# A change to a kernel

A Trainium2 kernel in raw Bass. Each change is traced through the code before it is run; then its result is given, and at the end why.

## The inputs

From the reference program:

~~~python
D_MODEL = 2048
BATCH = 1
SEQ = 256
DEPTH = 1
EPS = 1e-6
NSA_HEAD_DIM = 128
NSA_HEADS = D_MODEL // 256
NSA_KV_GROUPS = 2
NSA_HPG = NSA_HEADS // NSA_KV_GROUPS
NSA_WIDTH = NSA_HEADS * NSA_HEAD_DIM
NSA_KV_WIDTH = NSA_KV_GROUPS * NSA_HEAD_DIM
CMP_BLOCK = 32
CMP_STRIDE = 16
SLC_BLOCK = 64
SLC_TOPK = 16
WINDOW = 512
Q_BLOCK = 128
SEL_BIG = 1e6
RWKV_HEAD_DIM = 64
RWKV_HEADS = D_MODEL // 128
RWKV_WIDTH = RWKV_HEADS * RWKV_HEAD_DIM
W_RANK = 64
A_RANK = 64
G_RANK = 160
LNX_EPS = 64e-5
NSA_COLS = NSA_WIDTH + 6 * NSA_KV_WIDTH + 3 * NSA_HEADS
RWKV_COLS = 3 * RWKV_WIDTH + W_RANK + A_RANK + G_RANK
IN_COLS = NSA_COLS + RWKV_COLS
MIX_WIDTH = NSA_WIDTH + RWKV_WIDTH
MEM_TOKENS = 256
MEM_HEADS = 4
MEM_HEAD_DIM = D_MODEL // MEM_HEADS
N_GROUPS = 4
EXPERTS_PER_GROUP = 8
N_EXPERTS = N_GROUPS * EXPERTS_PER_GROUP
TOP_K_INNER = 2
EXPERT_FF = 256
kernel_name = "hymba_nsa_rwkv7_hiermoe_layer"
~~~

The reference program's inputs, by name, type and shape:

~~~text
x: float32 [1, 256, 2048]
mem: float32 [1, 256, 2048]
ln1_g: float32 [1, 2048]
w_in: float32 [1, 2048, 5944]
cmp_pos_k: float32 [1, 32, 128]
cmp_w1_k: float32 [1, 4096, 128]
cmp_w2_k: float32 [1, 128, 128]
cmp_pos_v: float32 [1, 32, 128]
cmp_w1_v: float32 [1, 4096, 128]
cmp_w2_v: float32 [1, 128, 128]
nsa_norm_g: float32 [1, 1024]
rwkv_mu: float32 [1, 3360]
rwkv_w0: float32 [1, 1024]
rwkv_w_up: float32 [1, 64, 1024]
rwkv_a0: float32 [1, 1024]
rwkv_a_up: float32 [1, 64, 1024]
rwkv_g_up: float32 [1, 160, 1024]
rwkv_k_k: float32 [1, 1024]
rwkv_k_a: float32 [1, 1024]
rwkv_r_k: float32 [1, 16, 64]
rwkv_lnx_g: float32 [1, 1024]
rwkv_lnx_b: float32 [1, 1024]
w_out: float32 [1, 2048, 2048]
ln_mem_g: float32 [1, 2048]
ln2_g: float32 [1, 2048]
wq_mem: float32 [1, 2048, 2048]
wk_mem: float32 [1, 2048, 2048]
wv_mem: float32 [1, 2048, 2048]
wo_mem: float32 [1, 2048, 2048]
ln3_g: float32 [1, 2048]
router_group_w: float32 [1, 2048, 4]
router_group_b: float32 [1, 4]
router_expert_w: float32 [1, 2048, 32]
router_expert_b: float32 [1, 32]
moe_w_gate: float32 [1, 32, 2048, 256]
moe_w_up: float32 [1, 32, 2048, 256]
moe_w_down: float32 [1, 32, 256, 2048]
lnf_g: float32 [2048]
~~~

## The kernel

This version passes the check below. Parts that the changes do not touch are left out, as marked.

~~~python
from contextlib import ExitStack
import concourse.bass as bass
from concourse import mybir
F32 = mybir.dt.float32
F32R = mybir.dt.float32r
I32 = mybir.dt.int32
ALU = mybir.AluOpType
ACT = mybir.ActivationFunctionType
AX = mybir.AxisListType
P = 128
T, D = 256, 2048
NT = T // P
NC = D // P
# ... lines 14 to 20 left out
CH = 64
# ... lines 22 to 27 left out
NGR, EPG, NE, FF = 4, 8, 32, 256
CAP = P
# ... lines 30 to 35 left out
BIG = -1e30
class Progress:
    def __init__(self, sem, steps):
        self.sem, self.steps, self.n = sem, list(steps), 0
        self.value = {k: i + 1 for i, k in enumerate(self.steps)}
        assert len(self.value) == len(self.steps)
    def at(self, key):
        return self.sem, self.value[key]
    def mark(self, key):
        assert self.steps[self.n] == key, (self.steps[self.n], key)
        self.n += 1
        return self.sem, 1
def decoder_layer(nc, x_in, mem, ln1_g, w_in, cmp_pos_k, cmp_w1_k, cmp_w2_k, cmp_pos_v, cmp_w1_v,
# ... lines 49 to 53 left out
    with ctx:
        def sem(name):
            return ctx.enter_context(nc.semaphore(name))
        ARENA = 52992
        FIXED = 25280
        arenas = [ctx.enter_context(nc.sbuf_tensor("arena_fixed", [P, FIXED], F32)),
                  ctx.enter_context(nc.sbuf_tensor("arena_phases", [P, ARENA - FIXED], F32))]
# ... lines 61 to 81 left out
        UN = NC * UC
# ... lines 83 to 88 left out
        ident = fixed.take(P)
# ... lines 90 to 131 left out
        X = r1.take(2, 2, 4, CH)
        AM = r1.take(2, 4, CH)
        Ps = r1.take(2, 4, CH)
        S = r1.take(2, 2, CH)
# ... lines 136 to 138 left out
        r1.at = blk_at
# ... lines 140 to 195 left out
        hs = (over("gathered_hi", hT_at, 2, NC, P), over("gathered_lo", ARENA - UN, 2, NC, P))
        r5 = Region(x_end, ARENA - UN)
        rw, rb, lnp = r5.take(NC, 36), r5.take(36), r5.take(NC)
        r5.at = -(-r5.at // 8) * 8
# ... lines 200 to 207 left out
        G = take_over("gather_onehots", NT, 2 * P)
        Gt = take_over("scatter_onehots", NT, P)
        wcol, wc1 = r5.take(2 * EPG), r5.take(1)
# ... lines 211 to 230 left out
        gd_, ge, geq, goh = (r5.take(2, NGR) for _ in range(4))
        rmax, rtop, pg, m2, e2, w1_, w2_ = (r5.take(2) for _ in range(7))
        d8, eq8, o1, o2, c8 = (r5.take(2, EPG) for _ in range(5))
        rtmp = r5.take(2, NE)
        comb = r5.take(2, NE + EPG)
        posm = r5.take(2, NGR + 1)
        wtie = r5.take(EPG)
        otmp = r5.take(4)
        oflag, kval, otmp4 = (r5.take(NGR) for _ in range(3))
        osum = r5.take(3)
        lgT = r5.take(T)
        ioti = small_i[:, 0:P]
        count_i = ctx.enter_context(nc.sbuf_tensor("visit_counts", [P, 4], I32))
# ... lines 244 to 253 left out
        bank = [ctx.enter_context(nc.psum_tensor(f"bank{i}", [P, 512], F32)) for i in range(8)]
        def b2(i, n=2):
            return bank[i][:, :].rearrange("p (a b) -> p a b", a=n)
# ... lines 257 to 319 left out
        pe_proj = Progress(sem("pe_projected"), proj)
        act_proj = Progress(sem("act_projection_copied"), proj + mem_units)
        pool_c = Progress(sem("pool_constants"), ["warm", "clear", "ident", "masks", "nsa", "moe"])
        pe_c = Progress(sem("pe_params"), ["prm"])
        dve_c = Progress(sem("dve_params"), ["prm", "mixm", "gds"])
        act_c = Progress(sem("act_params"), ["tm"])
        LV = range(1, 6)
        pe_rw = Progress(sem("pe_rwkv"), [
# ... lines 328 to 334 left out
        act_rw = Progress(sem("act_rwkv"), [
# ... lines 336 to 339 left out
        dve_rw = Progress(sem("dve_rwkv"), [
# ... lines 341 to 347 left out
        pool_rw = Progress(sem("pool_rwkv"), [
# ... lines 349 to 355 left out
        act_n = Progress(sem("act_norm"), [k for n in NORMS + ("nf",) for k in ([] if n in SUMMED else [(n, "sq")]) + [(n, "sqrt")]])
        dve_n = Progress(sem("dve_norm"), [k for n in NORMS for k in
# ... lines 358 to 360 left out
        act_mh = Progress(sem("mem_hi"), range(8))
        dve_ml = Progress(sem("mem_lo"), range(8))
        pe_n = Progress(sem("pe_norm"), [(n, f) for n in NORMS for f in range(fills[n])])
        HT = [(h, tt) for h in range(NH) for tt in range(NT)]
        NHT = len(HT)
        pe_a = Progress(sem("pe_nsa"), ["h", "sum", "kv"] + [
# ... lines 367 to 369 left out
        dve_a = Progress(sem("dve_nsa"), ["cube", "gelu", "kcmp"] + [
            k for i in range(NHT + 1) for k in
            ([("m", i)] if i < NHT else []) + ([("p", i - 1)] if i > 0 else [])])
        act_a = Progress(sem("act_nsa"), ["hcw", "hc", "th"] + [
# ... lines 374 to 376 left out
        pool_a = Progress(sem("pool_nsa"), ["blk"])
# ... lines 378 to 384 left out
        pe_m = Progress(sem("pe_mem"), [k for w, h in MEM_ORDER
                                        for k in ([(w, h, 0), (w, h, 1)] if w == "s" else [(w, h)])])
        dve_m = Progress(sem("dve_mem"), [k for h in range(MH) for k in
                                          [("m", h, 0), ("m", h, 1), ("p", h, 0), ("p", h, 1)]])
        act_m = Progress(sem("act_mem"), [k for w, h in MEM_ORDER
                                          for k in ([("e", h, 0), ("e", h, 1)] if w == "s" else [(w, h)])])
        def score_bank(h, tt):
            return bank[2 - 2 * (h % 2) + tt]
        def turned_bank(h):
            return bank[4 + 3 * (h % 2)]
# ... lines 395 to 401 stand in the diff
        BH = 6
        def half_unit(E, off):
            return off if E is None else BH * E + 4 + off
        def loads_of(E, off):
            return 1 if E is None else E + (2 if off < 4 else 1)
        pe_cm = sem("moe_weights_gathered")
        pe_hs, act_hs, dve_hs = sem("moe_gathered"), sem("moe_gathered_hi"), sem("moe_gathered_lo")
        act_th, dve_h1, dve_hid = sem("moe_tanh"), sem("moe_hidden_1"), sem("moe_hidden")
        pe_gt, dve_gt = sem("moe_onehots_transposed"), sem("moe_onehots_copied")
        pe_trh, act_tT, dve_tT = sem("moe_hidden_transposed"), sem("moe_hidden_hi"), sem("moe_hidden_lo")
        act_os, dve_os = sem("moe_down_hi"), sem("moe_down_lo")
# ... lines 413 to 418 stand in the diff
            key = units[u][0]
            if key == "x":
                return pe_n.at(("n1", 7))
            if key == "mem":
# ... lines 423 to 449 left out
        def bc(ap, *shape):
            return ap.broadcast_to([ap.shape[0], *shape])
        def flat(ap):
            return ap.rearrange("p a b -> p (a b)")
        block = ctx.enter_context(nc.Block())
        @block.sync
        def _(sp):
# ... lines 457 to 479 left out
            sp.wait_ge(*pool_c.at("clear"))
# ... lines 481 to 580 left out
            sp.wait_ge(*dve_r.at("ovi"))
            nov = sp.value_load(count_i[0:1, 0:1], min_val=0, max_val=1)
# ... lines 583 to 601 left out
        def _(pe):
# ... lines 603 to 647 left out
            pe.wait_ge(*pool_c.at("ident"))
            pe.transpose(bank[2][:, 0:P], tA[:, 0, 0:P], ident)
            pe.transpose(bank[2][:, P:2 * P], tB[:, 0, 0:P], ident).then_inc(*pe_c.mark("prm"))
            pe.wait_ge(*dve_n.at(("n1", "diag")))
            for f in range(8):
                norm_transpose("n1", f, x_slot, dg, lambda i: dve_n.at(("n1", "out", i)))
            pe.wait_ge(*dve_n.at(("n1", "out", 7)))
# ... lines 655 to 657 left out
            for g in range(NGRP):
# ... lines 659 to 691 left out
                for tt in range(NT):
# ... lines 693 to 700 left out
                    mm.then_inc(*pe_rw.mark(("G", g, tt)))
# ... lines 702 to 709 left out
                for lv in LV:
                    if lv == 1:
                        pe.wait_ge(*dve_rw.at(("G", g, 1)))
                        pe.wait_ge(*pool_rw.at(("AM", g, 1, 1)))
                    else:
                        pe.wait_ge(*pool_rw.at(("AM", g, lv)))
                        pe.wait_ge(*dve_rw.at(("X", g, lv - 1, 0)))
# ... lines 717 to 723 left out
                    if lv > 1:
                        pe.wait_ge(*dve_rw.at(("X", g, lv - 1, 1)))
                    if lv < 5:
# ... lines 727 to 730 left out
                        mm.then_inc(*pe_rw.mark(("X", g, lv, 0)))
# ... lines 732 to 735 left out
                    mm.then_inc(*pe_rw.mark(("X", g, lv, 1)))
# ... lines 737 to 756 left out
                for c in range(NCH):
# ... lines 758 to 761 left out
                    else:
                        pe.wait_ge(*dve_rw.at(("X", g, 5, 1)))
# ... lines 764 to 901 left out
            def nsa_transposes(i):
# ... lines 903 to 911 left out
                pe.transpose(bank[6][0:NCMP, 0:P], p_[:, 2 * T:2 * T + NCMP], ident).then_inc(*pe_a.mark(("t", i)))
# ... lines 913 to 1004 left out
            for what, h in MEM_ORDER:
                if what == "s":
                    memory_scores(h)
                elif what == "t":
# ... lines 1009 to 1020 left out
                if f in (3, 5, 7):
                    logits(2 * f - 6)
            logits(12).then_inc(*pe_r.mark("flat"))
            pe.wait_ge(*act_r.at("flat"))
# ... lines 1025 to 1031 stand in the diff
              .then_inc(*pe_r.mark("pos"))
# ... lines 1033 to 1056 stand in the diff
            def onehots(n, b):
                for tt in range(NT):
                    g = n % 2 * P
                    mm = pe.transpose(bank[b][:, 2 * P + tt * P:3 * P + tt * P], G[:, tt, g:g + P].bitcast(F32), ident)
                mm.then_inc(pe_gt, 1)
            def scatter(m, q):
                for f in (2 * q, 2 * q + 1):
# ... lines 1064 to 1066 left out
                    if not isinstance(m, int) or m or f >= 2:
                        pe.wait_ge(dve_sc, 8 * m + f - 1)
# ... lines 1069 to 1071 left out
                    mm.then_inc(pe_sc, 1)
            def split_ready(E, off):
                n = half_unit(E, off)
                pe.wait_ge(dve_lo, n + 1)
# ... lines 1076 to 1082 stand in the diff
                        mm = pe.matmul(bank[parity][:, :], hs[a][:, group % 2, NC // 4 * off + c, :],
                                       sl[:, b, c * 2 * FF:(c + 1) * 2 * FF], start=off + c + k == 0,
                                       stop=off == 3 and c == NC // 4 - 1 and k == 2)
                mm.then_inc(pe_hu, 1)
            def hidden_transposes(E, b):
                pe.wait_ge(dve_hid, E + 1)
                for j in range(2):
                    mm = pe.transpose(bank[b][:, j * P:j * P + P], hid[:, j * P:j * P + P], ident)
                mm.then_inc(pe_trh, 1)
            def down(E, start, stop, tail=False):
                pe.wait_ge(dve_tT, E + 1)
                for f in range(2):
                    off = f if tail else 4 + f
                    split_ready(E, off)
                    sl = spl[(4 + off) % SPLITS]
# ... lines 1098 to 1102 left out
            def body(E, parity, group, start=False, stop=False, fresh=False):
                gate_up(E, 0, parity, group, fresh)
                gate_up(E, 1, parity, group, fresh)
                hidden_transposes(E, 1 - parity)
                gate_up(E, 2, parity, group, fresh)
                gate_up(E, 3, parity, group, fresh)
                down(E, start, stop)
            def first_body(n):
                E = n * EPG
                gate_up(E, 0, 1, n)
                if n:
                    scatter(n - 1, 0)
                gate_up(E, 1, 1, n)
# ... lines 1116 to 1120 left out
                gate_up(E, 2, 1, n)
                if n:
                    scatter(n - 1, 2)
                gate_up(E, 3, 1, n)
# ... lines 1125 to 1128 left out
            def group(n):
                if n:
                    if n % 2 == 0:
                        gather(n // 2)
                    body(n * EPG - 1, 0, n, stop=True, fresh=n % 2 == 0)
                first_body(n)
                with pe.Fori(0, EPG // 2 - 1) as j:
# ... lines 1136 to 1147 stand in the diff
                group(NGR)
            last = nov * EPG + (NE - 1)
            hidden_transposes(last, 1)
            down(last, False, True, tail=True)
            for q in range(4):
                scatter(nov + (NGR - 1), q)
        @block.scalar
        def _(act):
            act_self_ = Chain(act, act_self)
            A = nc.scalar.activation
            def root(name):
                act.wait_ge(*dve_n.at((name, "var")))
                A(rms_s, rms_r, ACT.Sqrt).then_inc(*act_n.mark((name, "sqrt")))
            def sumsq(name, src, n, junk):
                for tt in range(NT):
                    ins = A(junk, src[:, tt, 0:n], ACT.Square, accum_out=rms_s[:, tt:tt + 1])
# ... lines 1164 to 1194 left out
            act.wait_ge(*pool_c.at("warm"))
# ... lines 1196 to 1199 left out
            ins.then_inc(*act_n.mark(("n1", "sq")))
            root("n1")
            act.wait_ge(*pool_c.at("masks"))
# ... lines 1203 to 1208 left out
            A(gds[0:32, 1, :], z[0:32, 3, :], ACT.Tanh, scale=0.5).then_inc(*act_c.mark("tm"))
# ... lines 1210 to 1220 left out
            for g in range(NGRP):
# ... lines 1222 to 1237 left out
                act.wait_ge(*dve_rw.at(("D", g)))
# ... lines 1239 to 1244 left out
                A(flat(tG), flat(tG), ACT.Sqrt).then_inc(*act_rw.mark(("sq1", g)))
# ... lines 1246 to 1264 left out
                for c in range(NCH):
                    act.wait_ge(*pe_rw.at(("Z", g, c)))
                    nc.scalar.copy(flat(Zs), bank[2][:, 0:P]).then_inc(*act_rw.mark(("Zs", g, c)))
# ... lines 1268 to 1272 left out
                nc.scalar.copy(flat(tA), bank[7][:, :]).then_inc(*act_rw.mark(("ys", g)))
# ... lines 1274 to 1276 left out
                A(flat(tG), flat(tG), ACT.Sqrt).then_inc(*act_rw.mark(("sq2", g)))
# ... lines 1278 to 1295 left out
            def mem_out(n):
# ... lines 1297 to 1299 left out
                nc.scalar.copy(dst, b2((len(proj) + n) % 2)).then_inc(*act_proj.mark(mem_units[n]))
# ... lines 1301 to 1315 left out
            nc.scalar.copy(flat(hc), bank[2][:, P:P + 64]).then_inc(*act_a.mark("hc"))
# ... lines 1317 to 1413 left out
            for what, h in MEM_ORDER:
                if what == "s":
                    for tt in range(NT):
# ... lines 1417 to 1419 left out
                        A(mp[:, h % 2, tt, :], score_bank(h, tt)[:, 0:T], ACT.Exp, bias=mst[:, h % 2, tt, 1:2],
                          scale=MHD ** -0.5, accum_out=mst[:, h % 2, tt, 2:3]).then_inc(*act_m.mark(("e", h, tt)))
                elif what == "t":
# ... lines 1423 to 1425 left out
                    nc.scalar.copy(flat(mpT[:, h % 2]), turned_bank(h)[:, :]).then_inc(*act_m.mark(("t", h)))
                else:
                    act.wait_ge(*pe_m.at(("o", h)))
                    for j in range(2):
                        ins = nc.scalar.copy(over_concat[:, 4 * h + 2 * j:4 * h + 2 * j + 2, :], b2(output_banks(h)[j]))
# ... lines 1431 to 1436 left out
            ready(ACT.Exp, 3)
            act.wait_ge(*dve_n.at(("n3", "diag")))
            for tt in range(NT):
                A(h3[0][:, tt, :].rearrange("q (c p) -> q c p", p=P), by_partition(x[:, tt, :]), ACT.Copy,
                  scale=rms_r[:, tt:tt + 1]).then_inc(*act_r.mark(("h3hi", tt)))
            def gathered(k):
                for f in range(8):
# ... lines 1444 to 1450 stand in the diff
                n = half_unit(E, off)
                j, hf = divmod(off + 4 * tail, 2)
                if hf == 0 and tail:
                    act.wait_ge(moe_full[0], 32 * (E + 1) + 16)
                elif hf == 0:
                    act.wait_ge(moe_full[j], (16 if j == 2 else 32) * loads_of(E, off))
                if E is not None or off >= SPLITS:
                    act.wait_ge(pe_hu, n + 1 - SPLITS)
                i = (off if E is None else 4 + off) % SPLITS
                nc.scalar.copy(split_half(i, 0, j), raw_half(j, hf, tail)).then_inc(act_hi, 1)
            for off in range(SPLITS):
                weights(None, off)
            act.wait_ge(*pe_r.at("flat"))
# ... lines 1464 to 1471 stand in the diff
            def hidden(E, b):
                act.wait_ge(pe_trh, E + 1)
                nc.scalar.copy(tTs[0][:, :, :], b2(b, 4)[:, 0:2, :]).then_inc(act_tT, 1)
# ... lines 1475 to 1480 left out
            def body(E, parity, first=0):
                for off in range(first, 4):
                    weights(E, off)
# ... lines 1484 to 1487 left out
            def first_body(n):
                E = n * EPG
# ... lines 1490 to 1506 left out
            def group(n):
                if n:
                    E = n * EPG - 1
                    if n % 2 == 0:
                        weights(E, 0)
                        weights(E, 1)
                        gathered(n // 2)
                    body(E, 0, first=0 if n % 2 else 2)
                first_body(n)
                with act.Fori(0, EPG // 2 - 1) as j:
                    for k in range(2):
                        body(n * EPG + 2 * j + 1 + k, k)
            gathered(0)
# ... lines 1520 to 1525 stand in the diff
            with act.If(nov > 0):
                group(NGR)
            last = nov * EPG + (NE - 1)
# ... lines 1529 to 1531 left out
            A(warmed[:, 0:2], warm, ACT.Sqrt)
            last_group = nov + (NGR - 1)
            done = half_unit(last, 2)
            def final_squares(f0, f1):
                for f in range(f0, f1):
                    q, tt = divmod(f, 2)
                    act.wait_ge(dve_sc, last_group * 8 + f + 1)
                    A(slot(1)[:, f * 512:f * 512 + 512], x[:, tt, q * 512:q * 512 + 512], ACT.Square,
# ... lines 1540 to 1548 left out
        def _(dve):
            link = Chain(dve, dve_self)
            V = nc.vector
            def rms(name, n):
                if name in SUMMED:
                    dve.wait_ge(squared, SUMMED[name])
                    link(V.tensor_reduce(rms_s, rms_p[:, :, 0:4] if name == "nf" else rms_p, AX.X, ALU.add))
# ... lines 1556 to 1559 left out
                link(V.reciprocal(rms_r, rms_s))
            def diagonals(name, n):
                rms(name, n)
                for tt in range(NT):
                    ins = V.tensor_scalar(dg[:, tt, :], ident, rms_r[:, tt:tt + 1], None, ALU.mult)
                ins.then_inc(*dve_n.mark((name, "diag")))
            def normed_out(name, f, gcol):
                tt, c4 = part(f)
                dve.wait_ge(*pe_n.at((name, f)))
                g_ = prm[:, gcol + 4 * c4:gcol + 4 * c4 + 4].unsqueeze(2)
                V.tensor_tensor(hT[:, 4 * c4:4 * c4 + 4, tt * P:tt * P + P], b2(4 + f % 4, 4), bc(g_, 4, P), ALU.mult)\
                    .then_inc(*dve_n.mark((name, "out", f)))
            def normed_lo(f, gain, dst, hi):
                tt, c4 = part(f)
                o = slice(tt * P, tt * P + P)
                for j in range(4):
                    c = 4 * c4 + j
                    ins = V.scalar_tensor_tensor(out=dst(c)[:, o], in0=bank[4 + f % 4][:, j * P:j * P + P], scalar=col(gain + c),
                                                 in1=hi(c)[:, o].bitcast(F32), op0=ALU.mult, op1=ALU.subtract)
                return ins
            dve.wait_ge(*pe_c.at("prm"))
            link(V.tensor_copy(prm, bank[2][:, 0:2 * P]))
            V.tensor_scalar(prm2[:, 0:16], prm[:, c_w0:c_w0 + 16], 0.5, None, ALU.mult)
            link(V.tensor_scalar(prm2[:, 16:24], prm[:, c_ka:c_ka + 8], -1.0, 1.0, ALU.mult, ALU.add))
            V.tensor_copy(prm2[:, 24:25], prm2[:, 23:24])\
                .then_inc(*dve_c.mark("prm"))
            diagonals("n1", D)
            for f in range(8):
                normed_out("n1", f, c_ln1)
            def shift_mix(dst, i, n, rows, mucol, tmp):
                link(V.tensor_tensor(tmp[0:rows, 0:n], zraw[0:rows, i:i + n, 0:T], zraw[0:rows, i:i + n, 1:T + 1],
                                     ALU.subtract))
                for j in range(n):
                    ins = V.scalar_tensor_tensor(out=dst[j], in0=tmp[0:rows, j, :], scalar=prm[0:rows, mucol + j:mucol + j + 1],
# ... lines 1594 to 1604 left out
            dve.wait_ge(*pool_c.at("masks"))
            for g in range(NGRP):
# ... lines 1607 to 1627 left out
                V.tensor_tensor(tA, tD, tA, ALU.subtract).then_inc(*dve_rw.mark(("D", g)))
                dve.wait_ge(*pe_rw.at(("ss", g)))
                V.tensor_scalar(flat(tG), bank[4][:, :], 1e-24, None, ALU.max).then_inc(*dve_rw.mark(("ssm", g)))
# ... lines 1631 to 1650 left out
                V.tensor_tensor(tI, b2(6), zv, ALU.mult).then_inc(*dve_rw.mark(("tI", g)))
# ... lines 1652 to 1654 left out
                for tt in range(NT):
                    dve.wait_ge(*pe_rw.at(("G", g, tt)))
                    masked(AB[:, tt], 2 + 2 * tt)
                    link(V.tensor_tensor(X[:, 0, tt], b2(5 + 2 * tt, 8)[:, 0:4, :], bc(M0.unsqueeze(1), 4, CH), ALU.mult))
                    V.tensor_tensor(X[:, 0, tt], X[:, 0, tt], bc(id64.unsqueeze(1), 4, CH), ALU.add)\
                        .then_inc(*dve_rw.mark(("G", g, tt)))
# ... lines 1661 to 1664 left out
                for lv in LV:
                    for i in range(2):
                        if lv == 5 and i == 0:
                            continue
                        dve.wait_ge(*pe_rw.at(("X", g, lv, i)))
                        if lv > 1:
                            dve.wait_ge(*dve_rw.at(("X", g, lv - 1, i)))
# ... lines 1672 to 1674 left out
                        V.tensor_tensor(o, o, bank[5 + 2 * i][:, :], ALU.add).then_inc(*dve_rw.mark(("X", g, lv, i)))
                for c in range(NCH):
                    dve.wait_ge(*pe_rw.at(("U", g, c)))
                    V.tensor_copy(flat(Us), bank[3][:, 0:P]).then_inc(*dve_rw.mark(("Us", g, c)))
# ... lines 1679 to 1735 left out
            V.tensor_copy(flat(vcmp)[0:NCMP], bank[3][0:NCMP, P:3 * P]).then_inc(*dve_a.mark("kcmp"))
# ... lines 1737 to 1741 left out
            dve.wait_ge(*pool_c.at("nsa"))
# ... lines 1743 to 1854 left out
            def h3_low(k):
                tt, cs = k // 2, slice(k % 2 * (NC // 2), k % 2 * (NC // 2) + NC // 2)
                if k % 2 == 0:
                    dve.wait_ge(*act_r.at(("h3hi", tt)))
# ... lines 1859 to 1866 left out
            h3_low(3).then_inc(*dve_r.mark("h3lo"))
            def weights(E, off, tail=False):
                j, hf = divmod(off + 4 * tail, 2)
                i = (off if E is None else 4 + off) % SPLITS
                dve.wait_ge(act_hi, half_unit(E, off) + 1)
                V.tensor_tensor(split_half(i, 1, j), raw_half(j, hf, tail), split_half(i, 0, j).bitcast(F32),
                                ALU.subtract).then_inc(dve_lo, 1)
            dve.wait_ge(*pool_c.at("moe"))
            dve.wait_ge(*pe_r.at("logits"))
            TT = V.tensor_tensor
            def first_only(dst, eq, w):
                n = w.shape[-1]
                link(TT(dst, eq, bc(w.unsqueeze(1), 2, n), ALU.mult))
                link(V.tensor_reduce(rtop, dst, AX.X, ALU.max))
                link(TT(dst, dst, bc(rtop.unsqueeze(2), 2, n), ALU.is_equal))
            link(TT(lg, bank[3][:, 0:2 * 64].rearrange("p (a b) -> p a b", a=2)[:, :, 0:36],
# ... lines 1883 to 1893 stand in the diff
            link(V.tensor_reduce(d8, tmp, AX.X, ALU.add))
# ... lines 1895 to 1922 stand in the diff
                                        scalar=1.0, in1=goh, op0=ALU.add, op1=ALU.mult))
            link(V.tensor_scalar(pg_, pg_, -1.0, None, ALU.add))
            V.tensor_copy(otmp[:, 0:2], posm[:, 0, 0:2]).then_inc(*dve_r.mark("posm"))
            dve.wait_ge(*dve_r.at("posm"))
            for tt in range(NT):
                for g in range(2):
                    ins = V.tensor_scalar(G[:, tt, g * P:g * P + P], iota_r, posm[:, tt, g:g + 1], None, ALU.is_equal)
            ins.then_inc(onehot_g, 1)
# ... lines 1931 to 1936 stand in the diff
                o = osp[q % 2]
                V.tensor_tensor(o[:, 1, :], bank[4 + q][:, :], o[:, 0, :].bitcast(F32), ALU.subtract).then_inc(dve_os, 1)
            def add(m, f):
                q, tt = divmod(f, 2)
# ... lines 1941 to 1956 stand in the diff
            def onehots(n, b):
                dve.wait_ge(pe_gt, n + 1)
                V.tensor_copy(Gt[:, :, :], b2(b, 4)[:, 2:4, :]).then_inc(dve_gt, 1)
            def hidden_values(E, parity, e):
                dve.wait_ge(act_th, E + 1)
                V.tensor_copy(wc1, wcol[:, bass.ds(e, 1)])
# ... lines 1963 to 1967 left out
            def hidden(E, b):
                dve.wait_ge(act_tT, E + 1)
                V.tensor_tensor(tTs[1][:, :, :], b2(b, 4)[:, 0:2, :], tTs[0][:, :, :].bitcast(F32), ALU.subtract)\
                    .then_inc(dve_tT, 1)
            def body(E, parity, e, first=0):
                for off in range(first, 4):
                    weights(E, off)
# ... lines 1975 to 1978 left out
            def first_body(n):
                E = n * EPG
# ... lines 1981 to 1998 left out
                    add(n - 1, 4)
                    add(n - 1, 5)
                weights(E, 5)
# ... lines 2002 to 2007 stand in the diff
                if n:
                    E = n * EPG - 1
                    if n % 2 == 0:
                        weights(E, 0)
                        weights(E, 1)
                        gathered(n // 2)
                    body(E, 0, n % 2 * EPG, first=0 if n % 2 else 2)
                first_body(n)
                with dve.Fori(0, EPG // 2 - 1) as j:
                    for k in range(2):
                        body(n * EPG + 2 * j + 1 + k, k, n % 2 * EPG + 2 * j + 2 + k)
# ... lines 2019 to 2043 stand in the diff
            weights(last, 0, tail=True)
            hidden(last, 1)
            weights(last, 1, tail=True)
            last_group = nov + (NGR - 1)
# ... lines 2048 to 2054 left out
            rms("nf", D)
            for f in range(4):
                tt, half = divmod(f, 2)
                o = x[:, tt, half * (D // 2):half * (D // 2) + D // 2]
                V.scalar_tensor_tensor(out=o, in0=o, scalar=rms_r[:, tt:tt + 1], in1=lnf[:, half * (D // 2):half * (D // 2) + D // 2],
                                       op0=ALU.mult, op1=ALU.mult).then_inc(*dve_n.mark(("nf", "out", f)))
        @block.gpsimd
        def _(pool):
# ... lines 2063 to 2067 left out
            G_.memset(warm, 0.0).then_inc(*pool_c.mark("warm"))
            G_.memset(tA[:, 0, 0:P], 0.0)
            G_.memset(tB[:, 0, 0:P], 0.0).then_inc(*pool_c.mark("clear"))
            link(G_.memset(ident, 0.0))
            link(select(ident, ALU.not_equal, 0, [[-1, P]], 1, fill=1.0))
            G_.memset(zraw, 0.0).then_inc(*pool_c.mark("ident"))
# ... lines 2074 to 2109 left out
            G_.tensor_copy(maskc[:, 0, 15:16], maskc[:, 0, 15:16]).then_inc(*pool_c.mark("masks"))
            for g in range(NGRP):
# ... lines 2112 to 2127 left out
                for tt in range(NT):
                    pool.wait_ge(*dve_rw.at(("G", g, tt)))
                    link(G_.tensor_tensor(X[:, 1, tt], AB[:, tt, :, 0, :], bc(MTk[:, 0, :].unsqueeze(1), 4, CH), ALU.mult))
                    G_.tensor_tensor(X[:, 1, tt], X[:, 1, tt], bc(id64.unsqueeze(1), 4, CH), ALU.add)\
# ... lines 2132 to 2137 left out
            for tt in range(NT):
                link(G_.memset(biasw[:, tt, :], 0.0))
                link(select(biasw[:, tt, :], ALU.is_ge, tt * P, [[-1, T]], 1, fill=BIG))
            G_.tensor_copy(biasw[:, 0, 0:1], biasw[:, 0, 0:1]).then_inc(*pool_c.mark("nsa"))
            pool.wait_ge(pe_loop, NLT)
            iota = G_.iota
            link(iota(ioti[:, 0:CAP], [[1, CAP]], base=0, channel_multiplier=0))
            link(G_.tensor_copy(iota_r, ioti[:, 0:CAP]))
            link(iota(ioti[:, 0:8], [[-1, 8]], base=8, channel_multiplier=0))
            link(G_.tensor_copy(wtie, ioti[:, 0:8]))
            link(iota(ioti[:, 0:NGR], [[1, NGR]], base=0, channel_multiplier=0))
            link(G_.tensor_copy(kval, ioti[:, 0:NGR]))
            link(G_.memset(ones, 1.0))
            link(G_.memset(strictU, 1.0))
            select(strictU, ALU.is_gt, 0, [[1, P]], -1).then_inc(*pool_c.mark("moe"))
            def onehots(k):
                pool.wait_ge(pe_gt, 2 * k)
                for tt in range(NT):
                    for g in range(2 if k < NGR // 2 else 1):
# ... lines 2157 to 2163 stand in the diff
        "nsa_norm_g", "rwkv_mu", "rwkv_w0", "rwkv_w_up", "rwkv_a0", "rwkv_a_up", "rwkv_g_up", "rwkv_k_k",
        "rwkv_k_a", "rwkv_r_k", "rwkv_lnx_g", "rwkv_lnx_b", "w_out", "ln_mem_g", "ln2_g", "wq_mem", "wk_mem",
        "wv_mem", "wo_mem", "ln3_g", "router_group_w", "router_group_b", "router_expert_w", "router_expert_b",
        "moe_w_gate", "moe_w_up", "moe_w_down", "lnf_g"]
_OUTS = [((1, T, D), "float32")]
# ... lines 2169 to 2186 left out
~~~

## The check

Each version is built for the chip and then run in the instruction-level simulator with its race detector on. The run must end, and the outputs must be finite and agree with the reference within bounds. A version can fail by a data race, a semaphore race, a deadlock, NaN or inf, wrong values, a read of memory that it has not written, or a refusal by the build. The simulator fills memory that was never written with NaN and refuses most reads of bytes that still belong to an earlier tile.

## Change 1, to the kernel above

~~~diff
--- before.py
+++ after.py
@@ -395,7 +395,7 @@
         def output_banks(h):
             return (2, 3) if h == MH - 1 else (5, 6)
         pe_r = Progress(sem("pe_router"), ["flat", "logits", "pos", "cnt"])
-        dve_r = Progress(sem("dve_router"), ["h3lo", "gd", "m2", "routed", "posm", "most", "ovi"])
+        dve_r = Progress(sem("dve_router"), ["h3lo", "gd", "goh", "posm", "most", "ovi", "m2", "routed", "spare"])
         act_r = Progress(sem("act_router"), [("h3hi", 0), ("h3hi", 1), "flat", "ge", "e2"])
         act_hi, dve_lo = sem("moe_weights_hi"), sem("moe_weights_lo")
         pe_hu = sem("moe_half_units_read")
@@ -413,6 +413,10 @@
         pe_sc, dve_sc = sem("moe_scattered"), sem("moe_added")
         onehot_g = sem("moe_gather_onehot")
         SRC_NA, SRC_N2, SRC_MEM = 1, 5, 13
+        def gather_banks(k):
+            return (3, 2, 0) if k else (3, 2, 4, 5, 6, 7)
+        def gather_bank(k, f):
+            return gather_banks(k)[f % len(gather_banks(k))]
         def part(f):
             return f % NT, f // NT
         def freed(u):
@@ -1025,7 +1029,7 @@
             for tt in range(NT):
                 mm = pe.transpose(bank[3][:, tt * 64:tt * 64 + 36], lgT[0:36, tt * P:tt * P + P], ident[0:36, 0:36])
             mm.then_inc(*pe_r.mark("logits"))
-            pe.wait_ge(*dve_r.at("routed"))
+            pe.wait_ge(*dve_r.at("goh"))
             pe.matmul(bank[3][:, 0:NGR], strictU, goh[:, 0, :], start=True, stop=True)
             pe.matmul(bank[3][:, 64:64 + NGR], ones, goh[:, 0, :], start=True, stop=False)
             pe.matmul(bank[3][:, 64:64 + NGR], strictU, goh[:, 1, :], start=False, stop=True)\
@@ -1033,24 +1037,29 @@
             for tt in range(NT):
                 mm = pe.matmul(bank[2][:, 128:128 + NGR], ones, goh[:, tt, :], start=tt == 0, stop=tt == 1)
             mm.then_inc(*pe_r.mark("cnt"))
-            def gather(k):
-                pe.wait_ge(onehot_g, k + 1)
-                if k:
-                    pe.wait_ge(dve_sc, 8 * (2 * k - 1))
+            def slot_weights(k, b):
                 for g in range(2 if k < NGR // 2 else 1):
                     at = (2 * k + g) * EPG
                     for tt in range(NT):
-                        mm = pe.matmul(bank[0][:, g * EPG:g * EPG + EPG], G[:, tt, g * P:g * P + P].bitcast(F32),
+                        mm = pe.matmul(bank[b][:, g * EPG:g * EPG + EPG], G[:, tt, g * P:g * P + P].bitcast(F32),
                                        comb[:, tt, at:at + EPG], start=tt == 0, stop=tt == 1)
                 mm.then_inc(pe_cm, 1)
+            def gather(k):
+                pe.wait_ge(onehot_g, k + 1)
+                banks = gather_banks(k)
+                if k:
+                    pe.wait_ge(dve_sc, 8 * (2 * k - 1))
+                    slot_weights(k, 0)
                 for f in range(8):
-                    if f >= 2:
-                        pe.wait_ge(dve_hs, 8 * k + f - 1)
+                    if f >= len(banks):
+                        pe.wait_ge(dve_hs, 8 * k + f - len(banks) + 1)
+                    elif banks[f] == 0:
+                        pe.wait_ge(dve_hs, 8 * k + 1)
                     for j in range(2):
                         c = 2 * f + j
                         for tt in range(NT):
                             for part in range(2):
-                                mm = pe.matmul(bank[3 - f % 2][:, j * 2 * P:j * 2 * P + 2 * P],
+                                mm = pe.matmul(bank[banks[f % len(banks)]][:, j * 2 * P:j * 2 * P + 2 * P],
                                                h3[part][:, tt, c * P:c * P + P],
                                                G[:, tt, :], start=tt + part == 0, stop=tt + part == 2)
                     mm.then_inc(pe_hs, 1)
@@ -1076,7 +1085,7 @@
             def gate_up(E, off, parity, group, fresh=False):
                 split_ready(E, off)
                 if fresh:
-                    pe.wait_ge(dve_hs, 8 * (group // 2) + 2 * off + 2)
+                    pe.wait_ge(dve_hs, 8 * (group // 2) + max(2 * off + 2, 6 if group else 0))
                 sl = spl[(off if E is None else 4 + off) % SPLITS]
                 for c in range(NC // 4):
                     for k, (a, b) in enumerate(PASSES):
@@ -1136,12 +1145,14 @@
                     for k in range(2):
                         body(n * EPG + 2 * j + 1 + k, k, n)
             pe.wait_ge(*dve_r.at("most"))
-            pe.wait_ge(*dve_r.at("h3lo"))
             gather(0)
-            for off in range(4):
-                gate_up(None, off, 0, 0, fresh=True)
+            gate_up(None, 0, 0, 0, fresh=True)
             pe.wait_ge(*dve_r.at("ovi"))
             nov = pe.value_load(count_i[0:1, 0:1], min_val=0, max_val=1)
+            for off in range(1, 4):
+                gate_up(None, off, 0, 0, fresh=True)
+            pe.wait_ge(*dve_r.at("routed"))
+            slot_weights(0, 4)
             for n in range(NGR):
                 group(n)
             with pe.If(nov > 0):
@@ -1444,7 +1455,7 @@
                     act.wait_ge(pe_hs, 8 * k + f + 1)
                     for j in range(2):
                         c = 2 * f + j
-                        ins = A(hs[0][:, :, c, :], b2(3 - f % 2)[:, j, :].rearrange("p (g s) -> p g s", g=2), ACT.Copy,
+                        ins = A(hs[0][:, :, c, :], b2(gather_bank(k, f))[:, j, :].rearrange("p (g s) -> p g s", g=2), ACT.Copy,
                                 scale=lnp[:, c:c + 1])
                     ins.then_inc(act_hs, 1)
             def weights(E, off, tail=False):
@@ -1464,8 +1475,6 @@
             nc.scalar.copy(lgT[0:36, :], bank[2][0:36, 0:T]).then_inc(*act_r.mark("flat"))
             act.wait_ge(*dve_r.at("gd"))
             A(ge, gd_, ACT.Exp).then_inc(*act_r.mark("ge"))
-            act.wait_ge(*dve_r.at("m2"))
-            A(e2, m2, ACT.Exp).then_inc(*act_r.mark("e2"))
             def tanh(E, parity, done):
                 act.wait_ge(pe_hu, done)
                 A(thm, bank[parity][:, 0:FF], ACT.Tanh, scale=0.5).then_inc(act_th, 1)
@@ -1520,6 +1529,8 @@
             weights(None, 3)
             act.wait_ge(*dve_r.at("ovi"))
             nov = act.value_load(count_i[0:1, 0:1], min_val=0, max_val=1)
+            act.wait_ge(*dve_r.at("m2"))
+            A(e2, m2, ACT.Exp).then_inc(*act_r.mark("e2"))
             tanh(0, 0, 4)
             for n in range(NGR):
                 group(n)
@@ -1883,11 +1894,12 @@
                     bc(rb.unsqueeze(1), 2, 36), ALU.add))
             link(V.tensor_reduce(rmax, lg[:, :, 0:NGR], AX.X, ALU.max))
             TT(gd_, lg[:, :, 0:NGR], bc(rmax.unsqueeze(2), 2, NGR), ALU.subtract).then_inc(*dve_r.mark("gd"))
-            dve.wait_ge(*act_r.at("ge"))
-            link(V.tensor_reduce(pg, ge, AX.X, ALU.add))
-            link(V.reciprocal(pg, pg))
+            dve.wait_ge(*dve_r.at("gd"))
             link(V.tensor_scalar(geq, gd_, 0.0, None, ALU.is_equal))
-            first_only(goh, geq, wtie[:, 0:NGR])
+            link(TT(goh, geq, bc(wtie[:, 0:NGR].unsqueeze(1), 2, NGR), ALU.mult))
+            link(V.tensor_reduce(rtop, goh, AX.X, ALU.max))
+            TT(goh, goh, bc(rtop.unsqueeze(2), 2, NGR), ALU.is_equal).then_inc(*dve_r.mark("goh"))
+            dve.wait_ge(*dve_r.at("goh"))
             lge = lg[:, :, NGR:].rearrange("p t (g j) -> p t j g", g=NGR)
             tmp = rtmp.rearrange("p t (j g) -> p t j g", g=NGR)
             link(TT(tmp, lge, bc(goh.unsqueeze(2), 2, EPG, NGR), ALU.mult))
@@ -1895,28 +1907,6 @@
             link(V.tensor_reduce(rmax, d8, AX.X, ALU.max))
             link(TT(d8, d8, bc(rmax.unsqueeze(2), 2, EPG), ALU.subtract))
             link(V.tensor_scalar(eq8, d8, 0.0, None, ALU.is_equal))
-            first_only(o1, eq8, wtie)
-            link(V.scalar_tensor_tensor(out=flat(d8), in0=flat(o1), scalar=BIG, in1=flat(d8), op0=ALU.mult, op1=ALU.add))
-            V.tensor_reduce(m2, d8, AX.X, ALU.max).then_inc(*dve_r.mark("m2"))
-            dve.wait_ge(*act_r.at("e2"))
-            link(TT(eq8, d8, bc(m2.unsqueeze(2), 2, EPG), ALU.is_equal))
-            first_only(o2, eq8, wtie)
-            link(V.tensor_scalar(w1_, e2, 1.0, None, ALU.add))
-            link(V.reciprocal(w1_, w1_))
-            link(TT(w1_, w1_, pg, ALU.mult))
-            link(TT(w2_, w1_, e2, ALU.mult))
-            link(V.tensor_scalar(w1_, w1_, 0.5, None, ALU.mult))
-            link(V.tensor_scalar(w2_, w2_, 0.5, None, ALU.mult))
-            link(TT(c8, o1, bc(w1_.unsqueeze(2), 2, EPG), ALU.mult))
-            link(TT(eq8, o2, bc(w2_.unsqueeze(2), 2, EPG), ALU.mult))
-            link(TT(c8, c8, eq8, ALU.add))
-            link(TT(o1, o1, o2, ALU.add))
-            for t in range(NT):
-                g4 = bc(goh[:, t].unsqueeze(2), NGR, EPG)
-                ins = TT(comb[:, t, 0:NE].rearrange("p (g j) -> p g j", g=NGR), g4, bc(c8[:, t].unsqueeze(1), NGR, EPG),
-                         ALU.mult)
-            ins.then_inc(*dve_r.mark("routed"))
-            dve.wait_ge(*dve_r.at("routed"))
             dve.wait_ge(*pe_r.at("pos"))
             pg_ = posm[:, :, 0:NGR]
             link(V.scalar_tensor_tensor(out=pg_, in0=bank[3][:, 0:2 * 64].rearrange("p (a b) -> p a b", a=2)[:, :, 0:NGR],
@@ -1931,6 +1921,47 @@
             dve.wait_ge(*pe_r.at("cnt"))
             V.tensor_scalar(oflag, bank[2][:, 128:128 + NGR], float(CAP), None, ALU.is_gt)\
                 .then_inc(*dve_r.mark("most"))
+            dve.wait_ge(*dve_r.at("most"))
+            link(TT(otmp4, oflag, kval, ALU.mult))
+            link(V.tensor_reduce(osum[:, 0:1], oflag, AX.X, ALU.add))
+            link(V.tensor_reduce(osum[:, 1:2], otmp4, AX.X, ALU.add))
+            link(V.scalar_tensor_tensor(out=osum[:, 2:3], in0=osum[:, 0:1], scalar=-(NGR - 1.0), in1=osum[:, 1:2],
+                                        op0=ALU.mult, op1=ALU.add))
+            link(V.tensor_scalar(osum[:, 2:3], osum[:, 2:3], NGR - 1.0, None, ALU.add))
+            V.tensor_copy(count_i[:, 0:3], osum).then_inc(*dve_r.mark("ovi"))
+            def expert_weights():
+                first_only(o1, eq8, wtie)
+                link(V.scalar_tensor_tensor(out=flat(d8), in0=flat(o1), scalar=BIG, in1=flat(d8), op0=ALU.mult, op1=ALU.add))
+                V.tensor_reduce(m2, d8, AX.X, ALU.max).then_inc(*dve_r.mark("m2"))
+                dve.wait_ge(*act_r.at("ge"))
+                link(V.tensor_reduce(pg, ge, AX.X, ALU.add))
+                link(V.reciprocal(pg, pg))
+                dve.wait_ge(*dve_r.at("m2"))
+                link(TT(eq8, d8, bc(m2.unsqueeze(2), 2, EPG), ALU.is_equal))
+                first_only(o2, eq8, wtie)
+                dve.wait_ge(*act_r.at("e2"))
+                link(V.tensor_scalar(w1_, e2, 1.0, None, ALU.add))
+                link(V.reciprocal(w1_, w1_))
+                link(TT(w1_, w1_, pg, ALU.mult))
+                link(TT(w2_, w1_, e2, ALU.mult))
+                link(V.tensor_scalar(w1_, w1_, 0.5, None, ALU.mult))
+                link(V.tensor_scalar(w2_, w2_, 0.5, None, ALU.mult))
+                link(TT(c8, o1, bc(w1_.unsqueeze(2), 2, EPG), ALU.mult))
+                link(TT(eq8, o2, bc(w2_.unsqueeze(2), 2, EPG), ALU.mult))
+                link(TT(c8, c8, eq8, ALU.add))
+                for t in range(NT):
+                    g4 = bc(goh[:, t].unsqueeze(2), NGR, EPG)
+                    ins = TT(comb[:, t, 0:NE].rearrange("p (g j) -> p g j", g=NGR), g4, bc(c8[:, t].unsqueeze(1), NGR, EPG),
+                             ALU.mult)
+                ins.then_inc(*dve_r.mark("routed"))
+                dve.wait_ge(*dve_r.at("routed"))
+            def overflow_slots():
+                link(TT(geq, pg_, bc(oflag.unsqueeze(1), 2, NGR), ALU.mult))
+                link(V.tensor_reduce(rtop, geq, AX.X, ALU.add))
+                link(V.tensor_scalar(posm[:, :, NGR:].rearrange("p t o -> p (t o)"), rtop, -float(CAP), None, ALU.add))
+                o4 = bc(oflag.unsqueeze(1).unsqueeze(1), 2, EPG, NGR)
+                link(TT(tmp, comb[:, :, 0:NE].rearrange("p t (g j) -> p t j g", g=NGR), o4, ALU.mult))
+                V.tensor_reduce(comb[:, :, NE:], tmp, AX.X, ALU.add).then_inc(*dve_r.mark("spare"))
             weights(None, 0)
             def down(m, q):
                 dve.wait_ge(act_os, 4 * m + q + 1)
@@ -1941,16 +1972,19 @@
                 dve.wait_ge(pe_sc, 8 * m + f + 1)
                 xs = x[:, tt, q * 512:q * 512 + 512]
                 V.tensor_tensor(xs, xs, bank[3 - f % 2][:, :], ALU.add).then_inc(dve_sc, 1)
-            def gathered(k):
+            def slot_weights(k, b):
                 dve.wait_ge(pe_cm, k + 1)
                 w = 2 * EPG if k < NGR // 2 else EPG
-                V.tensor_copy(wcol[:, 0:w], bank[0][:, 0:w])
+                V.tensor_copy(wcol[:, 0:w], bank[b][:, 0:w])
+            def gathered(k):
+                if k:
+                    slot_weights(k, 0)
                 for f in range(8):
                     dve.wait_ge(act_hs, 8 * k + f + 1)
                     for j in range(2):
                         c = 2 * f + j
                         ins = V.scalar_tensor_tensor(out=hs[1][:, :, c, :],
-                                                     in0=b2(3 - f % 2)[:, j, :].rearrange("p (g s) -> p g s", g=2),
+                                                     in0=b2(gather_bank(k, f))[:, j, :].rearrange("p (g s) -> p g s", g=2),
                                                      scalar=lnp[:, c:c + 1], in1=hs[0][:, :, c, :].bitcast(F32),
                                                      op0=ALU.mult, op1=ALU.subtract)
                     ins.then_inc(dve_hs, 1)
@@ -2002,6 +2036,8 @@
                 if n:
                     add(n - 1, 6)
                     add(n - 1, 7)
+                else:
+                    overflow_slots()
                 onehots(n, 0)
                 hidden_values(E + 1, 1, n % 2 * EPG + 1)
             def group(n):
@@ -2019,25 +2055,14 @@
             gathered(0)
             for off in range(1, 4):
                 weights(None, off)
-            dve.wait_ge(*dve_r.at("most"))
-            link(TT(geq, pg_, bc(oflag.unsqueeze(1), 2, NGR), ALU.mult))
-            link(V.tensor_reduce(rtop, geq, AX.X, ALU.add))
-            link(V.tensor_scalar(posm[:, :, NGR:].rearrange("p t o -> p (t o)"), rtop, -float(CAP), None, ALU.add))
-            o4 = bc(oflag.unsqueeze(1).unsqueeze(1), 2, EPG, NGR)
-            link(TT(tmp, comb[:, :, 0:NE].rearrange("p t (g j) -> p t j g", g=NGR), o4, ALU.mult))
-            link(V.tensor_reduce(comb[:, :, NE:], tmp, AX.X, ALU.add))
-            link(TT(otmp4, oflag, kval, ALU.mult))
-            link(V.tensor_reduce(osum[:, 0:1], oflag, AX.X, ALU.add))
-            link(V.tensor_reduce(osum[:, 1:2], otmp4, AX.X, ALU.add))
-            link(V.scalar_tensor_tensor(out=osum[:, 2:3], in0=osum[:, 0:1], scalar=-(NGR - 1.0), in1=osum[:, 1:2],
-                                        op0=ALU.mult, op1=ALU.add))
-            link(V.tensor_scalar(osum[:, 2:3], osum[:, 2:3], NGR - 1.0, None, ALU.add))
-            V.tensor_copy(count_i[:, 0:3], osum).then_inc(*dve_r.mark("ovi"))
-            dve.wait_ge(*dve_r.at("ovi"))
-            nov = dve.value_load(count_i[0:1, 0:1], min_val=0, max_val=1)
+            expert_weights()
+            slot_weights(0, 4)
             hidden_values(0, 0, 0)
             for n in range(NGR):
                 group(n)
+                if n == 0:
+                    dve.wait_ge(*dve_r.at("ovi"))
+                    nov = dve.value_load(count_i[0:1, 0:1], min_val=0, max_val=1)
             with dve.If(nov > 0):
                 group(NGR)
             last = nov * EPG + (NE - 1)
@@ -2157,7 +2182,7 @@
                         ins = G_.tensor_scalar(G[:, tt, g * P:g * P + P], iota_r, posm[:, tt, 2 * k + g:2 * k + g + 1],
                                                None, ALU.is_equal)
                 ins.then_inc(onehot_g, 1)
-            pool.wait_ge(*dve_r.at("ovi"))
+            pool.wait_ge(*dve_r.at("spare"))
             onehots(1)
             onehots(2)
 _INS = ["x", "mem", "ln1_g", "w_in", "cmp_pos_k", "cmp_w1_k", "cmp_w2_k", "cmp_pos_v", "cmp_w1_v", "cmp_w2_v",
~~~

### Trace

1. The hunks, in order.
- `dve_r` steps are reordered; "goh" is added, "routed" moves late and "spare" ends the list.
- `gather_banks` gives (3,2,4,5,6,7) for k = 0 and (3,2,0) for later k.
- PE: `pos` waits for "goh". `slot_weights(k, b)` is split from `gather`, and the `dve_hs` waits follow the bank list.
- PE: `gate_up(fresh)` waits for at least 6 in later groups.
- PE: the start drops the "h3lo" wait; `slot_weights(0, 4)` now follows the four first half units and a wait for "routed".
- ACT: `gathered` uses the bank list; `e2` moves after `weights(None, 3)`.
- DVE: `goh` is formed early, `ovi` right after `most`. `expert_weights`, `slot_weights(0, 4)` and `overflow_slots` come later, and `value_load` follows group 0.
- Pool waits for "spare".

2. Does the mark order agree with the list? DVE issues h3lo, gd, goh, posm, most, ovi, then m2 and routed in `expert_weights`, then spare in `first_body(0)`. The values are 1 to 9 in that order. "most" is 5, so PE's wait for it covers h3lo at 1. The assert in `mark` holds, and `overflow_slots` sits in the `else` of `if n:`, so it runs for n = 0 only.

3. Is `pos` early for bank 3? DVE reads the logits of bank 3 in the linked `lg` operation, long before "goh" is marked, so PE's overwrite follows that read. Bank 2 columns 128:132 receive counts after PE waited for ACT's "flat" copy. DVE reads them at "most", which PE awaits before `gather(0)`. Closed.

4. `gather(0)`, banks by f: 3,2,4,5,6,7,3,2. At f = 6 the wait is 6 - 6 + 1 = 1, the DVE read of f = 0; at f = 7 it is 2. DVE's read follows `act_hs`, so ACT's read is covered as well. Banks 4 to 7 had earlier users in the norm and memory phases; PE's waits for "flat" and "most" put all earlier ACT and DVE work behind it.

5. `gather(1)`: banks 3,2,0,3,2,0,3,2. `slot_weights(1, 0)` writes bank 0, then f = 2 waits for `dve_hs` ≥ 9, which follows DVE's `wcol` copy and its f = 0 operations. f = 3 waits for 9, f = 5 for 11 and f = 7 for 13, each the reader of f - 3. The last bank 0 fill is f = 5, read at 14; `gate_up` off = 0 waits for 8 + max(2,6) = 14. Before the gather, bank 0 held hidden transposes, and `down` waited for `dve_tT` after their last reader. Group 4 gives 16 + 6 = 22 alike. No fault here.

6. Is there a cycle at the start? ACT's `weights(None, 3)` needs `pe_hu` ≥ 1 (half unit 3, with three splits preloaded, as the calls indicate), which `gate_up(None, 0)` supplies. DVE then reaches m2, ACT does e2, DVE marks routed, PE runs `slot_weights(0, 4)`, and DVE's wait `pe_cm` ≥ 1 passes. ACT's `tanh(0, 0, 4)` needs `pe_hu` ≥ 4, given by the four first half units. No cycle.

7. Bank 4 for `slot_weights(0, 4)`: it was last filled at f = 2, and `gate_up(None, 3)` waited for `dve_hs` ≥ 8, after that read. The first `down` into bank 4 awaits `dve_tT` ≥ 1, issued by DVE after its copy out of bank 4. Ordered.

8. Neighbours of the moved `wcol` copy on DVE. The new sequence is `expert_weights()`, `slot_weights(0, 4)`, `hidden_values(0, 0, 0)`. Expanded, it reads:
`dve.wait_ge(pe_cm, k + 1)`; `V.tensor_copy(wcol[:, 0:w], bank[b][:, 0:w])` with w = 16; `dve.wait_ge(act_th, E + 1)` with value 1; `V.tensor_copy(wc1, wcol[:, bass.ds(e, 1)])` with e = 0.
The second copy reads column 0 of `wcol`, just written. The first copy has no `then_inc` and no `link`. Can `act_th` ≥ 1 imply that it has finished?

9. `act_th` is raised by `tanh(0, 0, 4)`, which waits for `pe_hu` ≥ 4. The fourth `pe_hu` increment is on `gate_up(None, 3)`, which PE issues before `slot_weights(0, 4)`, hence before `pe_cm` and before DVE's copy. ACT's nearest other prior waits, "ovi" and m2, are also before the copy. So tanh can finish before the `wcol` copy starts; the wait orders nothing about it.

10. Does issue order on DVE suffice? The Trainium skill's Vector engine page says the drain between operations does not make a same-engine read-after-write safe, and that a semaphore or an intervening operation is what removed stale reads. There is neither here. The code's own habit agrees: `posm` is awaited through `dve_r` before DVE reads it back, and dependent steps go through `link`.

11. Did the earlier version order the pair? There the copy opened `gathered(0)`, followed by eight `dve_hs` increments. `gate_up` waited for `dve_hs` up to 8, then `pe_hu` and tanh, so `act_th` ≥ 1 followed the copy; linked overflow steps and a wait for "ovi" also stood between. For k = 1 and 2 that chain survives, since the copy still precedes the `dve_hs` increments. Only k = 0 lost it.

12. Other moved reads. `comb[:, :, NE:]` is written before "spare"; Pool waits for spare before onehots, and PE's read in `slot_weights(2, 0)` awaits `onehot_g` 3, so that is ordered. ACT, SP and PE load `count_i` after "ovi". `pg`, `m2`, `o1` and `c8` go through links or waits. The lines of `hidden_values` after the `wc1` copy are left out, but cannot order an access before them.

13. Weighing: bank rotation, marks and waits hold up. One fault remains, present on every schedule: the `wcol` write and the adjacent `wcol` read for expert 0 have no completion wait between them. The race detector should report it as an unordered access to SBUF before any value is compared.

Verdict before the run: it fails with a data race (chance of passing: 6 in 100).

### Result

The version failed with a data race.

~~~text
RaceCondition: Single-core race (core 0)
READ(arena_phases) without proper synchronization with prior op WRITE(arena_phases) which is DVE instruction #863, but this READ is only synchronized with DVE instructions through #862.
Prior Instruction I-12113 : DVE TensorCopy wait:S[moe_weights_gathered]>=1 out=[dt.float32@arena_phases_set+21880:[[27712, 128], [1, 16]]] in=[dt.float32@bank4_set:[[512, 128], [1, 16]]] 
Current Instruction I-12115 : DVE TensorCopy wait:S[moe_tanh]>=1 out=[dt.float32@arena_phases_set+21896:[[27712, 128], [1, 1]]] in=[dt.float32@arena_phases_set+21880:[[27712, 128], [1, 1]]] 
~~~

## Trying a fix

Steps 8 to 11 found it: I-12113 (DVE #863) is `slot_weights(0, 4)` filling `wcol` at +21880; I-12115 is the `wc1` copy for expert 0, ordered only through #862. A completion wait is needed for k = 0; later calls keep their `dve_hs` chain.

~~~diff
--- before.py
+++ after.py
@@ -1976,5 +1976,7 @@
                 dve.wait_ge(pe_cm, k + 1)
                 w = 2 * EPG if k < NGR // 2 else EPG
-                V.tensor_copy(wcol[:, 0:w], bank[b][:, 0:w])
+                ins = V.tensor_copy(wcol[:, 0:w], bank[b][:, 0:w])
+                if k == 0:
+                    link(ins)
             def gathered(k):
                 if k:
~~~

For k = 0 `link` likely makes DVE wait for the `wcol` copy before `hidden_values(0, 0, 0)` reads column 0. The wait needs only DVE's own copy, so no cycle arises. Restricting it to k = 0 keeps a chained count out of `If(nov > 0)`, where `gathered(2)` runs conditionally. The main remaining risk is a second fault in the moved routing or bank rotation that the first race hid; the printed waits show none. Chance of passing: 86 in 100.

The patched version passed the check.

The run confirms that `link` on the k = 0 copy removes the reported race and that no other fault shows in the simulator; the patched version was not run on a chip. This is a cure: the read now waits for the write. It gives up only whatever overlap DVE had between that copy and its next step, and keeps the change's order. The forecast guessed at `Chain`, whose lines are left out; the pass fits that guess.

## Why change 1 failed

A wait orders a read after a write only if at least one increment that the wait cannot pass without comes after that write, directly or through other waits. The message shows the read ordered only through #862, which stops short of the copy, #863; the Trainium skill's Vector engine page agrees that drain does not make a same-engine read-after-write safe, and names a semaphore as a remedy. Before the change, the copy opened `gathered(0)`, ahead of the `dve_hs` increments on which `gate_up`, and then tanh, depended.

A chip could likewise read stale weights for expert 0; that page measured stale reads between consecutive DVE operations without a semaphore (this kernel on a chip: not run).

The trace in hindsight. The trace's forecast was right, and steps 8 to 10 decided it: the two adjacent copies, the tanh that hangs on `pe_hu` ≥ 4 before `pe_cm`, and the need for a completion wait. Step 11's account of the lost protection agrees with the code: for k = 1 and 2 the copy still precedes the `dve_hs` increments that `gate_up` awaits.

Step 6 rested on the preload count of the splits, which is not printed. The pass of the patched version settles, for the simulator and for the path that the run took at `If(nov > 0)`, the doubts of steps 4 to 7 and 12 over bank rotation, the start order and the moved marks, since it keeps those lines.

To carry over. When a write is moved past the increments through which its reader's wait reached it, trace that wait back again: if its chain now starts before the write, even an adjacent read on the same Vector queue is unordered, unless another wait or an explicit drain orders the pair.
